# A change to a kernel

A Trainium2 kernel in Tile for eight cores. Each change is traced through the code before it is run; then its result is given, and at the end why.

## The inputs

From the reference program:

~~~python
D_MODEL = 1024
BATCH = 1
SEQ = 512
DEPTH = 1
GRID_W = 64
CTX_LEN = 256
HEAD_DIM = 64
ROPE_THETA = 10000.0
NORM_EPS = 1e-6
Q_BLOCK = 128
DIFF_HEADS = 4
DIFF_V_DIM = 2 * HEAD_DIM
DIFF_WIDTH = DIFF_HEADS * DIFF_V_DIM
GQA_Q_HEADS = 8
GQA_KV_HEADS = 2
GQA_GROUP = GQA_Q_HEADS // GQA_KV_HEADS
GQA_WIDTH = GQA_Q_HEADS * HEAD_DIM
MIX_WIDTH = DIFF_WIDTH + GQA_WIDTH
GQA_KV_WIDTH = GQA_KV_HEADS * HEAD_DIM
IN_COLS = 3 * DIFF_WIDTH + GQA_WIDTH + 2 * GQA_KV_WIDTH
_IN_SPLITS = (DIFF_WIDTH, 2 * DIFF_WIDTH, 3 * DIFF_WIDTH,
              3 * DIFF_WIDTH + GQA_WIDTH, 3 * DIFF_WIDTH + GQA_WIDTH + GQA_KV_WIDTH)
PEER_HEADS = 8
PEER_N_KEYS = 128
PEER_N_EXPERTS = PEER_N_KEYS * PEER_N_KEYS
PEER_QUERY_DIM = 256
PEER_HALF = PEER_QUERY_DIM // 2
PEER_TOPK = 16
PEER_CHUNK = 128
kernel_name = "hymba_diffattn_gqa_peer_dit"
_drawn_inputs = setup_float32
def setup_float32(seed: int = 0) -> dict:
    key = jax.random.key(0)
    ks = jax.random.split(key, 24)
    D = D_MODEL
    nrm = lambda k, shape, s: jax.random.normal(k, shape, jnp.float32) * s
    return {
        "x": nrm(ks[0], (BATCH, SEQ, D), 1.0),
        "c": nrm(ks[1], (BATCH, D), 1.0),
        "ctx": nrm(ks[2], (BATCH, CTX_LEN, D), 1.0),
        "c_ctx": nrm(ks[3], (D,), 1.0),
        "w_mod": nrm(ks[4], (DEPTH, D, 6 * D), 0.5 * D ** -0.5),
        "b_mod": nrm(ks[5], (DEPTH, 6 * D), 0.01),
        "norm1_g": 1.0 + nrm(ks[6], (DEPTH, D), 0.02),
        "norm2_g": 1.0 + nrm(ks[7], (DEPTH, D), 0.02),
        "w_in": nrm(ks[8], (DEPTH, D, IN_COLS), D ** -0.5),
        "w_out": nrm(ks[9], (DEPTH, MIX_WIDTH, D), MIX_WIDTH ** -0.5),
        "diff_lq1": nrm(ks[10], (DEPTH, HEAD_DIM), 0.1),
        "diff_lk1": nrm(ks[11], (DEPTH, HEAD_DIM), 0.1),
        "diff_lq2": nrm(ks[12], (DEPTH, HEAD_DIM), 0.1),
        "diff_lk2": nrm(ks[13], (DEPTH, HEAD_DIM), 0.1),
        "diff_subln_g": 1.0 + nrm(ks[14], (DEPTH, DIFF_V_DIM), 0.02),
        "gqa_q_norm_g": 1.0 + nrm(ks[15], (DEPTH, HEAD_DIM), 0.02),
        "gqa_k_norm_g": 1.0 + nrm(ks[16], (DEPTH, HEAD_DIM), 0.02),
        "peer_wq": nrm(ks[17], (DEPTH, D, PEER_HEADS * PEER_QUERY_DIM), D ** -0.5),
        "peer_subkeys": nrm(ks[18], (DEPTH, PEER_HEADS, 2, PEER_N_KEYS, PEER_HALF), PEER_HALF ** -0.5),
        "peer_u": nrm(ks[19], (DEPTH, PEER_N_EXPERTS, D), D ** -0.5),
        "peer_v": nrm(ks[20], (DEPTH, PEER_N_EXPERTS, D), (PEER_HEADS * PEER_TOPK) ** -0.5),
        "final_norm_g": 1.0 + nrm(ks[21], (D,), 0.02),
    }
def setup_float32(seed=0):
    import zlib
    import numpy as np
    out = dict(_drawn_inputs(seed))
    spreads = {}
    factors = {'b_mod': 5.908,
     'norm1_g': 8.0,
     'norm2_g': 8.0,
     'diff_lq1': 8.0,
     'diff_lq2': 4.989,
     'diff_subln_g': 8.0,
     'gqa_q_norm_g': 8.0,
     'gqa_k_norm_g': 8.0,
     'peer_wq': 3.715,
     'peer_subkeys': 3.704,
     'peer_u': 4.157,
     'peer_v': 3.704,
     'final_norm_g': 2.743}
    for name, (base, spread) in spreads.items():
        noise = np.random.default_rng([zlib.crc32(name.encode()), seed]).standard_normal(out[name].shape)
        drawn = base * np.exp(spread * noise) if base else spread * noise
        out[name] = __import__('jax').numpy.asarray(drawn.astype(out[name].dtype))
    for name, factor in factors.items():
        out[name] = (out[name] * factor).astype(out[name].dtype)
    return out
def setup_inputs():
    return {k: jnp.asarray(v).astype(jnp.bfloat16) for k, v in setup_float32(0).items()}
~~~

## The kernel

This version passes the check below. Parts that the changes do not touch are left out, as marked.

~~~python
import contextlib
import math
import ml_dtypes
import numpy as np
import concourse.bass as bass
from concourse import mybir
BF = mybir.dt.bfloat16
F16 = mybir.dt.float16
F32 = mybir.dt.float32
U32 = mybir.dt.uint32
I32 = mybir.dt.int32
AF = mybir.ActivationFunctionType
OP = mybir.AluOpType
AX = mybir.AxisListType
EPS = 1e-6
LIMIT = 172032
KEEP = ("x1T", "h2", "gfr", "qT", "wq")
def input_shard_spec():
    eight = ("core_a", "core_b", "hbm")
    return {
        "peer_wq": (None, None, eight),
        "peer_subkeys": (None, eight, None, None, None),
        "peer_u": (None, eight, None),
        "peer_v": (None, eight, None),
    }
def _rope_tables():
    half = 16
    freqs = 10000.0 ** (-np.arange(half, dtype=np.float32) / half)
    n = np.arange(512)
    rows, cols = n // 64, n % 64
    cos = np.zeros((512, 64), np.float32)
    sin = np.zeros((512, 64), np.float32)
    for axis, pos in enumerate((rows, cols)):
        ang = pos.astype(np.float32)[:, None] * freqs[None, :].astype(np.float32)
        c, s = np.cos(ang), np.sin(ang)
# ... lines 36 to 41 left out
def kernel(tc, ins, outs):
    nc = tc.nc
    V, S, P, T, SY = nc.vector, nc.scalar, nc.gpsimd, nc.tensor, nc.sync
# ... lines 45 to 55 left out
    iota = np.tile(np.arange(128, dtype=np.float32), (128, 1))
    iota16 = np.tile(np.repeat(np.arange(16, dtype=np.float32), 16), (128, 1))
# ... lines 58 to 62 left out
    with contextlib.ExitStack() as st:
# ... lines 64 to 67 left out
        def bank(shape, dt, name, tag="b"):
            return ps.tile(shape, dt, name=name, tag=tag, bufs=2)
        def bank2(name):
            return ps.tile([128, 1024], F32, name=name, tag="s2", bufs=2)
        held, freed = [], []
        def big(shape, dt, name):
            size = -(-int(np.prod(shape[1:])) * mybir.dt.size(dt) // 32) * 32
            if size <= 600 or name in KEEP:
                return fx.tile(shape, dt, name=name)
            spots = {0, LIMIT - size} | {b for _, b, _ in held} | {a - size for a, _, _ in held if a >= size}
            spots |= {e for pair in freed for e in pair}
            best = None
            for lo in spots:
                hi = lo + size
                if hi > LIMIT or any(a < hi and lo < b for a, b, _ in held):
                    continue
                age = max([n + 1 for n, (a, b) in enumerate(freed) if a < hi and lo < b], default=0)
                key = (age, lo if size > 2100 else -lo, lo)
                if best is None or key < best:
                    best = key
            assert best is not None, (name, size, sorted(held))
            lo = best[2]
            held.append((lo, lo + size, name))
            return cp.tile(shape, dt, name=name, offset=lo)
        def done(*names):
            for n in names:
                for h in [x for x in held if x[2] == n]:
                    held.remove(h)
                    freed.append(h[:2])
# ... lines 97 to 106 left out
        sem = list(cc.sems)
        def send(dst, src, i, **kw):
            inc = cc.remote_dma_broadcast_einops(dst, src, remote_sem=sem[i], **kw)
            cc.wait_inc(sem[i], inc, acquire=[dst])
        ms = tc.manual_schedule()
# ... lines 112 to 115 left out
        S.dma_start(out=rows[0:8, :], in_=ins["c"][0].rearrange("(k p) -> k p", p=128))
        S.dma_start(out=rows[8:16, :], in_=ins["c_ctx"][:].rearrange("(k p) -> k p", p=128))
        bcst_t = big([128, 1536], BF, "bcst_t")
        SY.dma_start(out=bcst_t[:, 0:128], in_=bcst_d[:, 0:128])
        wm1 = big([128, 8, 256], BF, "wm1")
        SY.dma_start(out=wm1[:], in_=ins["w_mod"][0].rearrange("(k p) n -> p k n", p=128)[:, :, bass.ds(pid * 256, 256)])
# ... lines 122 to 126 left out
        SY.dma_start(out=rows[64:72, :], in_=ins["norm1_g"][0].rearrange("(k p) -> k p", p=128))
        idb = bcst_t[:, 0:128]
        iofx = bcst_t[:, 128:384].rearrange("p (a k) -> p a k", a=16)
        rselb = bcst_t[:, 384:1408].rearrange("p (g f) -> p g f", g=8)
        ones = big([128, 128], BF, "ones")
        P.memset(ones[:], 1.0)
        epst = big([128, 1], F32, "epst")
        P.memset(epst[:], EPS)
        QL = big([128, 4, 2, 128], F16, "QL")
        P.memset(QL[:], 0.0)
        def rsqrt_mean(dst, src, n):
            S.activation(dst, src, AF.Ln, scale=1.0 / n, bias=epst[: dst.shape[0], :])
            S.activation(dst, dst, AF.Exp, scale=-0.5)
        rp = bank([128, 16], BF, "rp")
        T.transpose(rp[:], rows[0:16, :], idb[0:16, 0:16])
        cols = big([128, 81], F32, "cols")
        sg = big([128, 16], F32, "sg")
# ... lines 144 to 148 left out
        CV = big([128, 8, 2, 2], F16, "CV")
# ... lines 150 to 153 left out
        for j in range(2):
            for k in range(8):
                for h in range(2):
                    T.matmul(mps[:, j * 2 : j * 2 + 2], lhsT=wm1[:, k, j * 128 : (j + 1) * 128], rhs=CV[:, k, h, :],
                             start=(k == 0 and h == 0), stop=(k == 7 and h == 1))
        mine1 = big([128, 4], F32, "mine1")
        V.tensor_copy(mine1[:], mps[:])
# ... lines 161 to 168 left out
        idh = big([128, 128], F16, "idh")
        V.tensor_copy(idh[:], idb)
        rope = big([128, 2, 4, 64], F32, "rope")
        SY.dma_start(out=rope[:], in_=rope_d[:, :].rearrange("p (a q d) -> p a q d", a=2, q=4))
# ... lines 173 to 183 left out
        lamv = big([128, 4, 64], BF, "lamv")
        for i, n in enumerate(("diff_lq1", "diff_lk1", "diff_lq2", "diff_lk2")):
            SY.dma_start(out=lamv[:, i, :], in_=ins[n][0].partition_broadcast(128))
        xo = big([64, 1024], BF, "xo")
# ... lines 188 to 198 left out
        SY.dma_start(out=cst_t[:], in_=cst_d[:, :])
        SY.dma_start(out=bcst_t[:, 128:1536], in_=bcst_d[:, 128:1536])
        idf = cst_t[:, 0:128]
        blk8 = cst_t[:, 128:256]
        fgr = big([8, 128], BF, "fgr")
        SY.dma_start(out=fgr[:], in_=ins["final_norm_g"][:].rearrange("(k p) -> k p", p=128))
        xT = big([128, 8, 768], BF, "xT")
        ss = big([128, 6], F32, "ss")
        rs = big([128, 6], F32, "rs")
        def sq(q):
            junk = wk.tile([128, 1024], BF, name="junk", bufs=1)
            S.activation(junk[:], xn[q // 2][:, q % 2, :], AF.Square, accum_out=ss[:, q : q + 1])
        def xtrans(q):
            xp = bank([128, 8, 128], BF, "xp", tag="u")
            for k in range(8):
                T.transpose(xp[:, k, :], xn[q // 2][:, q % 2, k * 128 : (k + 1) * 128], idb)
            V.tensor_copy(xT[:, :, q * 128 : (q + 1) * 128], xp[:])
        for q in range(3):
            xtrans(q)
            sq(q)
        rp2 = bank([128, 72], BF, "rp2")
        T.transpose(rp2[:], rows[0:72, :], idb[0:72, 0:72])
        V.tensor_copy(cols[:, 16:72], rp2[:, 16:72])
        bm = cols[:, 16:64]
# ... lines 223 to 225 left out
        A = big([128, 8, 2], F32, "A")
        AH = big([128, 8, 2], F32, "AH")
        AL = big([128, 8, 2], F32, "AL")
        B = big([128, 8, 2], F32, "B")
        SH = big([128, 8, 2, 2], F16, "SH")
        bc2 = lambda t: t.unsqueeze(2).to_broadcast([128, 8, 2])
        V.tensor_add(A[:], M1[:, 8:16, :], bc2(bm[:, 8:16]))
        V.tensor_add(B[:], M1[:, 0:8, :], bc2(bm[:, 0:8]))
# ... lines 234 to 240 left out
        FH = [big([128, 8, 128], F16, f"FH{i}") for i in range(3)]
        FL = [big([128, 8, 128], F16, f"FL{i}") for i in range(3)]
        FV = [big([128, 8, 192], F16, f"FV{i}") for i in range(2)]
        def fold(i, c0, w, lo_acts):
            for k in range(8):
                V.tensor_scalar_mul(FH[i][:, k, :], wi[:, k, c0 : c0 + 128], AH[:, k, w : w + 1])
                if k in lo_acts:
                    S.activation(FL[i][:, k, :], wi[:, k, c0 : c0 + 128], AF.Copy, scale=AL[:, k, w : w + 1])
                else:
                    V.tensor_scalar_mul(FL[i][:, k, :], wi[:, k, c0 : c0 + 128], AL[:, k, w : w + 1])
        xtrans(3)
# ... lines 252 to 262 left out
        def shift(c0, c1):
            for k in range(8):
                T.matmul(shp[:, c0:c1], lhsT=SH[:, k, :, :].rearrange("p w h -> p (w h)"), rhs=wi[:, k, c0:c1], start=(k == 0), stop=(k == 7))
            S.copy(shw[:, 0, c0:c1], shp[:, c0:c1])
            V.tensor_sub(shw[:, 1, c0:c1], shp[:, c0:c1], shw[:, 0, c0:c1])
        def spread(dst, parts):
            for w, c0, c1, o in parts:
                for a in range(2):
                    T.matmul(dst[:, o : o + c1 - c0], lhsT=selt[:, w * 128 : (w + 1) * 128], rhs=shw[:, a, c0:c1], start=(a == 0), stop=(a == 1))
        CT = big([128, 2, 4, 2, 64], F32, "CT")
        ST = big([128, 2, 4, 2, 64], F32, "ST")
# ... lines 274 to 280 left out
        for g in (1, 0):
# ... lines 282 to 284 left out
            P.tensor_copy(ST[:, g, :, 0, :], rope[:, 1, :, :])
            P.tensor_mul(CT[:, g, :, 1, :], rope[:, 0, :, :], gkf[:, 0, g : g + 1, :].to_broadcast([128, 4, 64]))
            P.tensor_mul(ST[:, g, :, 1, :], rope[:, 1, :, :], gkf[:, 1, g : g + 1, :].to_broadcast([128, 4, 64]))
            if g == 1:
                for w in (1, 0):
                    P.tensor_mul(FV[w][:], wi[:, :, 256:448], A[:, :, w].unsqueeze(2).to_broadcast([128, 8, 192]))
        done("xn0", "xn1", "xn2", "rope")
        Y = big([128, 2, 4, 2, 64], F32, "Y")
        Yc = big([128, 2, 2, 64], F32, "Yc")
        VV = big([128, 6, 192], F16, "VV")
        ssg = big([128, 10], F32, "ssg")
        rsg = big([128, 10], F32, "rsg")
        Z = big([128, 2, 4, 2, 64], F32, "Z")
        t2 = big([128, 2, 4, 2, 64], F32, "t2")
        sqc = big([128, 2, 64], F32, "sqc")
        QH = big([128, 4, 2, 2, 64], F16, "QH")
        KN = big([128, 6, 2, 2, 64], F16, "KN")
        KT = [big([128, 768], F16, f"KT{hd}") for hd in range(2)]
        QHT = [big([128, 2, 512], F16, f"QT{hd}") for hd in range(2)]
        two_k, two_q = bank2("two_k"), bank2("two_q")
        PKx, PKc = two_k[:, 0:512], two_k[:, 512:768]
        PQ = two_q[:, 0:512]
        PV = [two_q[:, 512:896], None, None]
        def project(dst, q, parts):
            for n_, W_ in enumerate(parts):
                for k in range(8):
                    T.matmul(dst, lhsT=xT[:, k, q * 128 : (q + 1) * 128], rhs=W_[:, k, :],
                             start=(n_ == 0 and k == 0), stop=(n_ == len(parts) - 1 and k == 7))
        fh = lambda t: t.rearrange("p h d -> p (h d)")
        def split_k(sl, Zk):
            S.copy(KN[:, sl, :, 0, :], Zk)
            V.tensor_sub(KN[:, sl, :, 1, :], Zk, KN[:, sl, :, 0, :])
        def trans_k(lo, n):
            for hd in range(2):
                kp = bank([128, n * 128], F16, "kp", tag="u")
                for j in range(n):
                    T.transpose(kp[:, j * 128 : (j + 1) * 128], KN[:, lo + j, hd, :, :].rearrange("p a d -> p (a d)"), idh[:])
                (S.copy if hd == 0 else V.tensor_copy)(KT[hd][:, lo * 128 : (lo + n) * 128], kp[:])
        def split_q(sl):
            zf = Z[:, 0, sl, :, :].rearrange("p q h d -> p (q h) d")
            qh = QH[:, sl, :, :, :].rearrange("p q h a d -> p (q h) a d")
            S.copy(qh, zf.unsqueeze(2).to_broadcast([128, zf.shape[1], 2, 64]))
            V.tensor_sub(QL[:, sl, :, 0:64], Z[:, 0, sl, :, :], QH[:, sl, :, 0, :])
        def trans_q(a):
            for hd in range(2):
                qp = bank([128, 2, 256], F16, "qp", tag="u")
                for j in range(2):
                    T.transpose(qp[:, 0, j * 128 : (j + 1) * 128], QH[:, 2 * a + j, hd, :, :].rearrange("p a d -> p (a d)"), idh[:])
                    T.transpose(qp[:, 1, j * 128 : (j + 1) * 128], QL[:, 2 * a + j, hd, :], idh[:])
                (S.copy if hd == 0 else V.tensor_copy)(QHT[hd][:, :, a * 256 : (a + 1) * 256], qp[:])
        def rope_side(g, sl, o):
            n = sl.stop - sl.start
            f = lambda t: t[:, g, sl, :, :].rearrange("p q h d -> p (q h d)")
            hv = lambda t: f(t).rearrange("p (a h i) -> p a h i", h=2, i=16)
            sqx = wk.tile([128, 4, 64], F32, name="sqx", bufs=1)
# ... lines 340 to 346 left out
            Zg = Z[:, g, sl, 1, :]
            V.tensor_mul(Zg, Zg, rsg[:, o : o + n].unsqueeze(2).to_broadcast([128, n, 64]))
        shift(0, 128)
        for q in range(2):
            project(PKc[:, q * 128 : (q + 1) * 128], q, (FH[1], FL[1]))
        sk = bank([128, 256], F32, "sk")
        spread(sk, ((0, 0, 128, 0), (1, 0, 128, 128)))
        S.copy(shb_k[:].rearrange("p w n -> p (w n)"), sk[:])
        fold(2, 128, 0, (1, 3, 5, 7))
        for q in range(4):
# ... lines 357 to 366 left out
        for q in range(4):
            project(PQ[:, q * 128 : (q + 1) * 128], 2 + q, (FH[2], FL[2]))
            if q == 0:
                spread(sv, ((0, 128, 448, 0), (1, 256, 448, 320)))
                S.copy(shb_v[:], sv[:])
        for j in range(2):
            V.scalar_tensor_tensor(Yc[:, j, 1, :], Yc[:, j, 1, :], rsg[:, 8 + j : 9 + j], gkf[:, 0, 1, :], op0=OP.mult, op1=OP.mult)
# ... lines 374 to 376 left out
        def project_v(t):
            if t % 2 == 0 and t:
                PV[t // 2] = bank([128, 384], F32, "pv")
            project(PV[t // 2][:, (t % 2) * 192 : (t % 2 + 1) * 192], t, (FV[1 if t < 2 else 0],))
        def evac_v(t):
            o = 320 if t < 2 else 128
            V.scalar_tensor_tensor(VV[:, t, :], PV[t // 2][:, (t % 2) * 192 : (t % 2 + 1) * 192], rs[:, t : t + 1],
                                   shb_v[:, o : o + 192], op0=OP.mult, op1=OP.add)
# ... lines 385 to 403 left out
        def score(u):
            hd, q = u % 2, u // 2
            sp = bank2("sp")
            for a in range(2):
                lq = QHT[hd][:, a, q * 128 : (q + 1) * 128]
                T.matmul(sp[:, 0:512], lhsT=lq, rhs=KT[hd][:, 0:512], start=(a == 0), stop=(a == 1))
                T.matmul(sp[:, 512:768], lhsT=lq, rhs=KT[hd][:, 512:768], start=(a == 0), stop=(a == 1))
            nm = wk.tile([128, 1], F32, name="nm", bufs=4)
            V.tensor_reduce(nm[:], sp[:, 0:768], axis=AX.X, op=OP.max, negate=True)
            sm = wk.tile([128, 1], F32, name="sm", bufs=4)
            S.activation(pts[u % 4][:], sp[:, 0:768], AF.Exp, bias=nm[:], accum_out=sm[:])
            st_[u] = sm
        def ptrans(u):
            pt, pT = pts[u % 4], pTs[u % 3]
            pp = bank([128, 768], F16, "pp", tag="u")
            for kt in range(6):
                T.transpose(pp[:, kt * 128 : (kt + 1) * 128], pt[:, kt * 128 : (kt + 1) * 128], idh[:])
            V.tensor_copy(pT[:, 0:512], pp[:, 0:512])
            S.copy(pT[:, 512:768], pp[:, 512:768])
            V.reciprocal(st_[u][:], st_[u][:])
        def values(u):
            hd, q = u % 2, u // 2
            c0, c1 = (0, 128) if hd == 0 else (128, 192)
            op_ = bank([128, 128], F32, "op_")
            for kt in range(6):
                T.matmul(op_[:, 0 : c1 - c0], lhsT=pTs[u % 3][:, kt * 128 : (kt + 1) * 128], rhs=VV[:, kt, c0:c1], start=(kt == 0), stop=(kt == 5))
            S.activation(osb[:, q, c0:c1], op_[:, 0 : c1 - c0], AF.Copy, scale=st_[u][:])
        mps2 = None
        def mod2_part(j):
            for k in range(8):
                for h in range(2):
                    T.matmul(mps2[:, j : j + 1], lhsT=wm2[:, k, j * 128 : (j + 1) * 128], rhs=CV[:, k, h, 0:1],
                             start=(k == 0 and h == 0), stop=(k == 7 and h == 1))
        score(0)
        score(1)
        trans_q(1)
        for t in range(3):
            evac_v(t)
        score(2)
        ptrans(0)
        for t in range(3, 6):
            evac_v(t)
        score(3)
        ptrans(1)
        values(0)
        for u in range(4, 8):
            score(u)
            ptrans(u - 2)
            values(u - 3)
        for u in (6, 7):
            ptrans(u)
            values(u - 1)
        values(7)
        send(oR[:], osb[:].rearrange("p q d -> p (q d)"), 2, rearrange="R (S p) f -> S (R p) f")
        mps2 = bank([128, 4], F32, "mps2")
        for j in range(4):
            mod2_part(j)
        mine2 = big([128, 4], F32, "mine2")
        V.tensor_copy(mine2[:], mps2[:])
        send(mod2[:], mine2[:], 1, repeat="R p f -> S p R f")
        done("KN", "QH", "QL", "KT0", "KT1", "QT0", "QT1", "VV", "pt0", "pt1", "pt2", "pt3", "pT0", "pT1", "pT2")
        done("CT", "ST", "Y", "Yc", "Z", "t2", "sqc", "gkf", "shb_k", "shb_v", "wm2")
        u_src = ins["peer_u"][0].rearrange("(i p) d -> p i d", p=128)
        uT, uns = [], []
        def u_load(c, after=None):
            uT.append(big([128, 8, 256], BF, f"uT{c}"))
            uns.append(big([128, 2, 1024], BF, f"un{c}"))
            if after is not None:
                P.tensor_copy(uns[c][:, 0, 0:1], after)
            SY.dma_start(out=uns[c][:], in_=u_src[:, c * 2 : c * 2 + 2, :])
        def u_trans(i, eng, tag="u"):
            up = bank([128, 8, 128], BF, "up", tag=tag)
            for k in range(8):
                T.transpose(up[:, k, :], uns[i // 2][:, i % 2, k * 128 : (k + 1) * 128], idb)
            eng(uT[i // 2][:, :, (i % 2) * 128 : (i % 2 + 1) * 128], up[:])
            if i % 2 == 1:
                done(f"un{i // 2}")
        for c in range(4):
            u_load(c)
        rp3 = bank([128, 81], BF, "rp3")
        T.transpose(rp3[:], rows[0:81, :], idb[0:81, 0:81])
        V.tensor_copy(cols[:, 72:81], rp3[:, 72:81])
        n2 = cols[:, 72:80]
        sub = cols[:, 80:81]
        lpr = big([128, 2, 64], F32, "lpr")
        lv = lamv[:].rearrange("p (a b) d -> p a b d", b=2)
        V.tensor_mul(lpr[:], lv[:, :, 0, :], lv[:, :, 1, :])
        ls = big([128, 2], F32, "ls")
        V.tensor_reduce(ls[:], lpr[:], axis=AX.X, op=OP.add)
        S.activation(ls[:], ls[:], AF.Exp)
        nlam = big([128, 1], F32, "nlam")
        lam_init = 0.8 - 0.6 * math.exp(0.0)
        V.tensor_sub(nlam[:], ls[:, 1:2], ls[:, 0:1])
        V.tensor_scalar_add(nlam[:], nlam[:], -lam_init)
        subg = big([128, 1], F32, "subg")
        V.tensor_scalar_mul(subg[:], sub, 1.0 - lam_init)
        xoT = big([128, 8, 64], BF, "xoT")
        xop = bank([128, 8, 64], BF, "xop")
        for k in range(8):
            T.transpose(xop[:, k, :], xo[:, k * 128 : (k + 1) * 128], idb[0:64, 0:64])
        V.tensor_copy(xoT[:], xop[:])
        m2 = big([128, 32], F32, "m2")
        V.tensor_add(m2[:], mod2[:].rearrange("p r f -> p (r f)"), bm[:, 16:48])
        g1, B2, g2 = m2[:, 0:8], m2[:, 8:16], m2[:, 24:32]
        A2 = big([128, 8], F32, "A2")
        V.scalar_tensor_tensor(A2[:], m2[:, 16:24], 1.0, n2, op0=OP.add, op1=OP.mult)
        skT = big([128, 2, 128], BF, "skT")
        skp = bank([128, 2, 128], BF, "skp")
        for a in range(2):
            T.transpose(skp[:, a, :], skn[:, a, :], idb)
        V.tensor_copy(skT[:], skp[:])
        u_trans(0, S.copy)
        oRv = oR[:].rearrange("p (q d) -> p q d", q=4)
        dp = bank([128, 4, 128], F16, "dp")
        gp = bank([128, 4, 64], F32, "gp")
        idv = idh[:].rearrange("p (r s t) -> p r s t", r=4, s=2)
        for q in range(4):
            T.transpose(dp[:, q, :], oRv[:, q, 0:128], idh[:])
        for s in range(2):
            for q in range(4):
                T.matmul(gp[s * 64 : (s + 1) * 64, q, :], lhsT=oRv[:, q, 128:192], rhs=idv[:, :, s, :], start=True, stop=True)
        dpv = dp[:].rearrange("p q (h s t) -> p q h s t", h=4, s=2)
        OT = big([128, 8, 4, 16], F16, "OT")
        nl1 = big([128, 4, 4, 16], F32, "nl1")
        V.tensor_scalar_mul(nl1[:].rearrange("p h q t -> p q h t"), dpv[:, :, :, 1, :], nlam[:])
        od = big([128, 4, 4, 16], F32, "od")
        V.tensor_add(od[:].rearrange("p h q t -> p q h t"), nl1[:].rearrange("p h q t -> p q h t"), dpv[:, :, :, 0, :])
        S.copy(OT[:, 4:8, :, :].rearrange("p r q t -> p q r t"), gp[:].rearrange("p q (r t) -> p q r t", r=4))
        sqd = big([128, 256], BF, "sqd")
        odf = od[:].rearrange("p h q t -> p (h q t)")
        V.tensor_mul(sqd[:], odf, odf)
        dsp = bank([128, 256], F32, "dsp")
        T.matmul(dsp[:], lhsT=ones[:], rhs=sqd[:], start=True, stop=True)
        xps_ = bank([128, 8, 64], F32, "xps_")
        def out_proj(dt, kk, first, last):
            T.matmul(xps_[:, dt, :], lhsT=wo[:, kk, dt * 128 : (dt + 1) * 128], rhs=OT[:, kk, :, :].rearrange("p q t -> p (q t)"),
                     start=first, stop=last)
        u_trans(1, V.tensor_copy)
        for c in range(4, 8):
            u_load(c, od[:, 0, 0, 0:1])
        rsd = big([128, 256], F32, "rsd")
        rsqrt_mean(rsd[:], dsp[:], 128)
        V.scalar_tensor_tensor(OT[:, 0:4, :, :].rearrange("p h q t -> p (h q t)"), odf, subg[:],
                               rsd[:], op0=OP.mult, op1=OP.mult)
        for dt in range(8):
            for kk in (4, 5, 6, 7, 0, 1, 2, 3):
                out_proj(dt, kk, kk == 4, kk == 3)
        u_trans(2, S.copy)
        x1T = big([128, 8, 64], F32, "x1T")
        sq1 = big([128, 8, 64], BF, "sq1")
        xa = big([128, 8, 64], F32, "xa")
        halves = [slice(0, 4), slice(4, 8)]
        for hs in halves:
            V.tensor_mul(x1T[:, hs, :], xps_[:, hs, :], g1[:, hs].unsqueeze(2).to_broadcast([128, 4, 64]))
            V.tensor_add(x1T[:, hs, :], x1T[:, hs, :], xoT[:, hs, :])
            S.activation(sq1[:, hs, :], x1T[:, hs, :], AF.Square)
        V.tensor_mul(xa[:], x1T[:], A2[:].unsqueeze(2).to_broadcast([128, 8, 64]))
        s1p = bank([128, 64], F32, "s1p")
        for k in range(8):
            T.matmul(s1p[:], lhsT=ones[:], rhs=sq1[:, k, :], start=(k == 0), stop=(k == 7))
        rs2 = big([128, 64], F32, "rs2")
        rsqrt_mean(rs2[:], s1p[:], 1024)
        V.tensor_mul(xa[:], xa[:], rs2[:].unsqueeze(1).to_broadcast([128, 8, 64]))
        h2 = big([128, 8, 64], F16, "h2")
        V.tensor_add(h2[:], xa[:], B2.unsqueeze(2).to_broadcast([128, 8, 64]))
        done("wo", "osb", "xoT", "OT", "nl1", "od", "sqd", "rsd", "sq1", "xa", "xo")
        send(hT[:], h2[:].rearrange("p k t -> p (k t)"), 3, repeat="R p f -> S p R f")
        iox = big([128, 128, 16], BF, "iox")
        P.tensor_copy(iox[:], bcst_t[:, 1408:1536].unsqueeze(2).to_broadcast([128, 128, 16]))
        ebase = big([128, 16], F32, "ebase")
        P.memset(ebase[:], math.e)
        act = big([128, 4, 16, 128], BF, "act")
        x1g = big([128, 4, 128], F32, "x1g")
        xpg = bank([128, 4, 128], F32, "xpg")
        xst = big([128, 4, 16, 8], F32, "xst")
        P.tensor_copy(xst[:], x1T[:].rearrange("p g (q t) -> p q t g", q=4))
        for q in range(4):
            T.transpose(xpg[:, q, :], xst[:, q, :, :].rearrange("p t g -> p (t g)"), idf)
        V.tensor_copy(x1g[:], xpg[:])
        fgp = bank([128, 8], BF, "fgp")
        T.transpose(fgp[:], fgr[:], idb[0:8, 0:8])
        fgc = big([128, 8], F32, "fgc")
        V.tensor_copy(fgc[:], fgp[:])
        gfr = big([128, 2, 128], F32, "gfr")
        gfp = bank([128, 2, 128], F32, "gfp")
        for a, src in enumerate((g2, fgc[:])):
            rep = big([128, 16, 8], F32, f"rep{a}")
            P.tensor_copy(rep[:], src.unsqueeze(1).to_broadcast([128, 16, 8]))
            T.transpose(gfp[:, a, :], rep[:].rearrange("p t g -> p (t g)"), idf)
        V.tensor_copy(gfr[:], gfp[:])
        for i in range(3, 7):
            u_trans(i, S.copy if i % 2 == 0 else V.tensor_copy)
        def hk(k):
            return hT[:, :, k * 64 : (k + 1) * 64]
        qT = big([128, 2, 4, 8, 16], F16, "qT")
        for a in range(2):
            qp_ = bank([128, 8, 4, 16], F32, "qp_")
            for k in range(8):
                T.matmul(qp_[:], lhsT=wq[:, k, a * 128 : (a + 1) * 128], rhs=hk(k), start=(k == 0), stop=(k == 7))
            (S.copy if a else V.tensor_copy)(qT[:, a, :, :, :].rearrange("p q r t -> p r q t"), qp_[:])
        scs, parts = {}, {}
        def route_scores(q):
            sc = bank([128, 2, 128], F32, "sc")
            for a in range(2):
                T.matmul(sc[:, a, :], lhsT=qT[:, a, q, :, :].rearrange("p r t -> p (r t)"), rhs=skT[:, a, :], start=True, stop=True)
            scs[q] = sc
        def route_top(q):
            sc = scs[q]
            v16 = wk.tile([128, 2, 16], F32, name="v16")
            ix = wk.tile([128, 2, 16], U32, name="ix")
            for a in range(2):
                w1 = wk.tile([128, 128], F32, name="w1")
                V.max(v16[:, a, 0:8], sc[:, a, :])
                V.max_index(ix[:, a, 0:8], v16[:, a, 0:8], sc[:, a, :])
                V.match_replace(w1[:], in_to_replace=v16[:, a, 0:8], in_values=sc[:, a, :], imm_value=-3e38)
                V.max(v16[:, a, 8:16], w1[:])
                V.max_index(ix[:, a, 8:16], v16[:, a, 8:16], w1[:])
            ixf = wk.tile([128, 2, 16], BF, name="ixf")
            V.tensor_copy(ixf[:], ix[:])
            cand = wk.tile([128, 16, 16], F32, name="cand")
            V.tensor_tensor(cand[:], v16[:, 0, :].unsqueeze(2).to_broadcast([128, 16, 16]),
                            v16[:, 1, :].unsqueeze(1).to_broadcast([128, 16, 16]), op=OP.add)
            cf = cand[:].rearrange("p a b -> p (a b)")
            best = wk.tile([128, 16], F32, name="best")
            pos = wk.tile([128, 16], U32, name="pos")
            w2 = wk.tile([128, 256], F32, name="w2")
            V.max(best[:, 0:8], cf)
            V.max_index(pos[:, 0:8], best[:, 0:8], cf)
            V.match_replace(w2[:], in_to_replace=best[:, 0:8], in_values=cf, imm_value=-3e38)
            V.max(best[:, 8:16], w2[:])
            V.max_index(pos[:, 8:16], best[:, 8:16], w2[:])
            ex = wk.tile([128, 16], F32, name="ex")
            zs = wk.tile([128, 1], F32, name="zs")
            V.tensor_scalar(ex[:], best[:], best[:, 0:1], None, op0=OP.subtract)
            P.tensor_tensor(ex[:], ebase[:], ex[:], op=OP.pow)
            ab = wk.tile([128, 2, 16], U32, name="ab")
            V.tensor_scalar(ab[:, 0, :], pos[:], 4, None, op0=OP.logical_shift_right)
            V.tensor_scalar(ab[:, 1, :], pos[:], 15, None, op0=OP.bitwise_and)
            abf = wk.tile([128, 2, 16], BF, name="abf")
            V.tensor_copy(abf[:], ab[:])
            ct = wk.tile([128, 3, 16], BF, name="ct")
            eq = wk.tile([128, 2, 16, 16], BF, name="eq")
            V.tensor_tensor(eq[:], abf[:].unsqueeze(2).to_broadcast([128, 2, 16, 16]),
                            iofx.unsqueeze(1).to_broadcast([128, 2, 16, 16]), op=OP.is_equal)
            V.tensor_mul(eq[:], eq[:], ixf[:].unsqueeze(3).to_broadcast([128, 2, 16, 16]))
            with nc.allow_low_precision("key indices below 128 are exact in bf16"):
                V.tensor_reduce(ct[:, 0:2, :], eq[:].rearrange("p c a k -> p c k a"), axis=AX.X, op=OP.add)
            parts[q] = ct, ex, zs
        def route_gate(q):
            ct, ex, zs = parts[q]
            V.tensor_reduce(zs[:], ex[:], axis=AX.X, op=OP.add)
            V.reciprocal(zs[:], zs[:])
            V.tensor_scalar_mul(ct[:, 2, :], ex[:], zs[:])
        def route_send(q):
            ct = parts[q][0]
            tp = bank([16, 3, 128], BF, "tp")
            for a in range(3):
                T.transpose(tp[:, a, :], ct[:, a, :], idb)
            cto = wk.tile([16, 3, 128], BF, name="cto", bufs=4)
            V.tensor_copy(cto[:], tp[:])
            send(cr[q][:], cto[:], 4 + q, rearrange="R k c (S t) -> S (R k) c t")
        hot = {}
        def one_hot(q):
            At = big([128, 128, 16], BF, f"At{q}")
            Bt = big([128, 128, 16], BF, f"Bt{q}")
            bc = lambda c: cr[q][:, c, :].unsqueeze(1).to_broadcast([128, 128, 16])
            V.tensor_tensor(Bt[:], iox[:], bc(1), op=OP.is_equal)
            V.tensor_tensor(At[:], iox[:], bc(0), op=OP.is_equal)
            hot[q] = At, Bt, big([128, 8, 16, 16], BF, f"Gs{q}")
        def one_hot_gate(q):
            At = hot[q][0]
            V.tensor_tensor(At[:], At[:], cr[q][:, 2, :].unsqueeze(1).to_broadcast([128, 128, 16]), op=OP.mult)
        def gates(q, half, n, tag):
            At, Bt, Gs = hot[q]
            for g in range(half * 8, half * 8 + 8, n):
                gps = bank2("gps")[:].rearrange("p (t f) -> p t f", t=8) if n == 8 else bank([128, 4, 128], F32, "gps4", tag="u")[:]
                for t in range(n):
                    T.matmul(gps[:, t, :], lhsT=Bt[:, :, g + t], rhs=At[:, :, g + t], start=True, stop=True)
                S.copy(Gs[:, :, :, g : g + n].rearrange("p s i t -> p t (s i)"), gps)
            if half:
                send(Gr[q][:], Gs[:].rearrange("p s i t -> p s (i t)"), 8 + q, rearrange="R p S f -> S p R f")
                done(f"At{q}", f"Bt{q}", f"Gs{q}")
        vt = []
        v_src = ins["peer_v"][0].rearrange("(i p) d -> p i d", p=128)
        def expert_in(i):
            ap_ = bank([128, 8, 4, 16], F32, "ap_", tag="u")
            for k in range(8):
                T.matmul(ap_[:], lhsT=uT[i // 2][:, k, (i % 2) * 128 : (i % 2 + 1) * 128], rhs=hk(k), start=(k == 0), stop=(k == 7))
            S.activation(act[:, :, i, :].rearrange("p q (r t) -> p r q t", t=16), ap_[:], AF.Gelu)
            if i % 2 == 0:
                t = big([128, 2, 1024], BF, f"vt{i // 2}")
                S.copy(t[:, 0, 0:1], act[:, 0, i, 0:1])
                SY.dma_start(out=t[:], in_=v_src[:, i : i + 2, :])
                vt.append(t)
            else:
                done(f"uT{i // 2}")
        Ws = {}
        def weigh(q, lo, hi):
            if lo == 0:
                Ws[q] = big([128, 16, 128], BF, f"W{q}")
            V.tensor_mul(Ws[q][:, lo:hi, :].rearrange("p i (r t) -> p i r t", t=16),
                         act[:, q, lo:hi, :].rearrange("p i (r t) -> p i r t", t=16),
                         Gr[q][:].rearrange("p r (i t) -> p i r t", t=16)[:, lo:hi])
        route_scores(0)
        route_scores(1)
        route_top(0)
        route_gate(0)
        for i in range(16):
            if i < 9:
                u_trans(7 + i, S.copy, "s2")
            expert_in(i)
            if i == 3:
                route_send(0)
                route_top(1)
                one_hot(0)
                route_gate(1)
                one_hot_gate(0)
            if i == 7:
                route_scores(2)
                route_send(1)
                route_top(2)
                one_hot(1)
                route_gate(2)
                one_hot_gate(1)
            if i in (8, 9):
                gates(0, i - 8, 8, "s2")
            if i == 11:
                route_scores(3)
                route_send(2)
                weigh(0, 0, 8)
                route_top(3)
                one_hot(2)
                route_gate(3)
            if i in (12, 13):
                gates(1, i - 12, 8, "s2")
        S.preload_act_table_set("natural_log_exp_and_others")
        weigh(0, 8, 16)
        one_hot_gate(2)
        ysum = {}
        def finish_sum(q):
            rp_ = bank([128, 128], F32, "rp_")
            for g in range(8):
                T.matmul(rp_[:], lhsT=rselb[:, g, :], rhs=pr[q][g // 4][:, g % 4 * 128 : (g % 4 + 1) * 128], start=(g == 0), stop=(g == 7))
            y = wk.tile([128, 128], F32, name="y")
            V.tensor_mul(y[:], rp_[:], gfr[:, 0, :])
            V.tensor_add(y[:], y[:], x1g[:, q, :])
            ysq = wk.tile([128, 128], F32, name="ysq")
            ys = wk.tile([128, 1], F32, name="ys")
            S.activation(ysq[:], y[:], AF.Square, accum_out=ys[:])
            ysum[q] = y, ys
        def finish_norm(q):
            y, ys = ysum[q]
            yp = bank([128, 1], F32, "yp")
            T.matmul(yp[:], lhsT=blk8, rhs=ys[:], start=True, stop=True)
            yr_s = wk.tile([128, 1], F32, name="yr_s")
            rsqrt_mean(yr_s[:], yp[:], 1024)
            yo = wk.tile([128, 128], BF, name="yo")
            V.scalar_tensor_tensor(yo[:], y[:], yr_s[:], gfr[:, 1, :], op0=OP.mult, op1=OP.mult)
            send(yr[q][:], yo[:], 20 + q, repeat="R (p g) f -> S (R p) (g f)", sizes={"g": 8})
            SY.dma_start(out=out[0, q * 128 : (q + 1) * 128, :], in_=yr[q][:])
        for q in range(4):
            vp = bank2("vp")
            pb = wk.tile([128, 1024], BF, name="pb")
            for h in range(2):
                for i in range(16):
                    if i == 8:
                        if q == 0 and h == 0:
                            route_send(3)
                        if q == 0 and h == 1:
                            one_hot(3)
                            one_hot_gate(3)
                        if q and h:
                            finish_norm(q - 1)
                    T.matmul(vp[:, h * 512 : (h + 1) * 512], lhsT=Ws[q][:, i, :], rhs=vt[i // 2][:, i % 2, h * 512 : (h + 1) * 512], start=(i == 0), stop=(i == 15))
                V.tensor_copy(pb[:, h * 512 : h * 512 + 256], vp[:, h * 512 : h * 512 + 256])
                S.copy(pb[:, h * 512 + 256 : (h + 1) * 512], vp[:, h * 512 + 256 : (h + 1) * 512])
                send(pr[q][h][:], pb[:, h * 512 : (h + 1) * 512], 12 + 2 * q + h, rearrange="R (S p) f -> S (R p) f")
                if q == 0:
                    for half in range(2):
                        gates(2 + h, half, 4, "u")
                    if h == 0:
                        weigh(1, 0, 16)
                if h == 0 and q:
                    finish_sum(q - 1)
                    if q < 3:
                        weigh(q + 1, 0, 16)
        finish_sum(3)
        finish_norm(3)
        ms.__exit__(None, None, None)
~~~

## The check

Each version is built for the chip and then run in the instruction-level simulator with its race detector on. The run must end, and the outputs must be finite and agree with the reference within bounds. A version can fail by a data race, a semaphore race, a deadlock, NaN or inf, wrong values, a read of memory that it has not written, or a refusal by the build. The simulator fills memory that was never written with NaN and refuses most reads of bytes that still belong to an earlier tile. Tile gives a tile its slot at its first write; tiles of one tag take their slots in the order in which the code first writes them, while other ready work may be reordered; a deadlock over slots is found when the kernel is built.

## Change 1, to the kernel above

~~~diff
--- before.py
+++ after.py
@@ -463,6 +463,10 @@
         send(mod2[:], mine2[:], 1, repeat="R p f -> S p R f")
         done("KN", "QH", "QL", "KT0", "KT1", "QT0", "QT1", "VV", "pt0", "pt1", "pt2", "pt3", "pT0", "pT1", "pT2")
         done("CT", "ST", "Y", "Yc", "Z", "t2", "sqc", "gkf", "shb_k", "shb_v", "wm2")
+        iox = big([128, 128, 16], BF, "iox")
+        P.tensor_copy(iox[:], bcst_t[:, 1408:1536].unsqueeze(2).to_broadcast([128, 128, 16]))
+        ebase = big([128, 16], F32, "ebase")
+        P.memset(ebase[:], math.e)
         u_src = ins["peer_u"][0].rearrange("(i p) d -> p i d", p=128)
         uT, uns = [], []
         def u_load(c, after=None):
@@ -505,6 +509,13 @@
         m2 = big([128, 32], F32, "m2")
         V.tensor_add(m2[:], mod2[:].rearrange("p r f -> p (r f)"), bm[:, 16:48])
         g1, B2, g2 = m2[:, 0:8], m2[:, 8:16], m2[:, 24:32]
+        fgp = bank([128, 8], BF, "fgp")
+        T.transpose(fgp[:], fgr[:], idb[0:8, 0:8])
+        fgc = big([128, 8], F32, "fgc")
+        V.tensor_copy(fgc[:], fgp[:])
+        reps = [big([128, 16, 8], F32, f"rep{a}") for a in range(2)]
+        for a, src in enumerate((g2, fgc[:])):
+            P.tensor_copy(reps[a][:], src.unsqueeze(1).to_broadcast([128, 16, 8]))
         A2 = big([128, 8], F32, "A2")
         V.scalar_tensor_tensor(A2[:], m2[:, 16:24], 1.0, n2, op0=OP.add, op1=OP.mult)
         skT = big([128, 2, 128], BF, "skT")
@@ -552,11 +563,13 @@
         x1T = big([128, 8, 64], F32, "x1T")
         sq1 = big([128, 8, 64], BF, "sq1")
         xa = big([128, 8, 64], F32, "xa")
+        xst = big([128, 4, 16, 8], F32, "xst")
         halves = [slice(0, 4), slice(4, 8)]
         for hs in halves:
             V.tensor_mul(x1T[:, hs, :], xps_[:, hs, :], g1[:, hs].unsqueeze(2).to_broadcast([128, 4, 64]))
             V.tensor_add(x1T[:, hs, :], x1T[:, hs, :], xoT[:, hs, :])
             S.activation(sq1[:, hs, :], x1T[:, hs, :], AF.Square)
+        P.tensor_copy(xst[:], x1T[:].rearrange("p g (q t) -> p q t g", q=4))
         V.tensor_mul(xa[:], x1T[:], A2[:].unsqueeze(2).to_broadcast([128, 8, 64]))
         s1p = bank([128, 64], F32, "s1p")
         for k in range(8):
@@ -568,31 +581,19 @@
         V.tensor_add(h2[:], xa[:], B2.unsqueeze(2).to_broadcast([128, 8, 64]))
         done("wo", "osb", "xoT", "OT", "nl1", "od", "sqd", "rsd", "sq1", "xa", "xo")
         send(hT[:], h2[:].rearrange("p k t -> p (k t)"), 3, repeat="R p f -> S p R f")
-        iox = big([128, 128, 16], BF, "iox")
-        P.tensor_copy(iox[:], bcst_t[:, 1408:1536].unsqueeze(2).to_broadcast([128, 128, 16]))
-        ebase = big([128, 16], F32, "ebase")
-        P.memset(ebase[:], math.e)
         act = big([128, 4, 16, 128], BF, "act")
+        for i in range(3, 7):
+            u_trans(i, S.copy if i % 2 == 0 else V.tensor_copy)
         x1g = big([128, 4, 128], F32, "x1g")
         xpg = bank([128, 4, 128], F32, "xpg")
-        xst = big([128, 4, 16, 8], F32, "xst")
-        P.tensor_copy(xst[:], x1T[:].rearrange("p g (q t) -> p q t g", q=4))
         for q in range(4):
             T.transpose(xpg[:, q, :], xst[:, q, :, :].rearrange("p t g -> p (t g)"), idf)
         V.tensor_copy(x1g[:], xpg[:])
-        fgp = bank([128, 8], BF, "fgp")
-        T.transpose(fgp[:], fgr[:], idb[0:8, 0:8])
-        fgc = big([128, 8], F32, "fgc")
-        V.tensor_copy(fgc[:], fgp[:])
         gfr = big([128, 2, 128], F32, "gfr")
         gfp = bank([128, 2, 128], F32, "gfp")
-        for a, src in enumerate((g2, fgc[:])):
-            rep = big([128, 16, 8], F32, f"rep{a}")
-            P.tensor_copy(rep[:], src.unsqueeze(1).to_broadcast([128, 16, 8]))
-            T.transpose(gfp[:, a, :], rep[:].rearrange("p t g -> p (t g)"), idf)
+        for a in range(2):
+            T.transpose(gfp[:, a, :], reps[a][:].rearrange("p t g -> p (t g)"), idf)
         V.tensor_copy(gfr[:], gfp[:])
-        for i in range(3, 7):
-            u_trans(i, S.copy if i % 2 == 0 else V.tensor_copy)
         def hk(k):
             return hT[:, :, k * 64 : (k + 1) * 64]
         qT = big([128, 2, 4, 8, 16], F16, "qT")
@@ -673,14 +674,14 @@
         def one_hot_gate(q):
             At = hot[q][0]
             V.tensor_tensor(At[:], At[:], cr[q][:, 2, :].unsqueeze(1).to_broadcast([128, 128, 16]), op=OP.mult)
-        def gates(q, half, n, tag):
+        def gates(q, part, n):
             At, Bt, Gs = hot[q]
-            for g in range(half * 8, half * 8 + 8, n):
+            for g in range(part * n, part * n + n, n):
                 gps = bank2("gps")[:].rearrange("p (t f) -> p t f", t=8) if n == 8 else bank([128, 4, 128], F32, "gps4", tag="u")[:]
                 for t in range(n):
                     T.matmul(gps[:, t, :], lhsT=Bt[:, :, g + t], rhs=At[:, :, g + t], start=True, stop=True)
                 S.copy(Gs[:, :, :, g : g + n].rearrange("p s i t -> p t (s i)"), gps)
-            if half:
+            if part == 16 // n - 1:
                 send(Gr[q][:], Gs[:].rearrange("p s i t -> p s (i t)"), 8 + q, rearrange="R p S f -> S p R f")
                 done(f"At{q}", f"Bt{q}", f"Gs{q}")
         vt = []
@@ -726,16 +727,17 @@
                 route_gate(2)
                 one_hot_gate(1)
             if i in (8, 9):
-                gates(0, i - 8, 8, "s2")
+                gates(0, i - 8, 8)
             if i == 11:
                 route_scores(3)
-                route_send(2)
                 weigh(0, 0, 8)
                 route_top(3)
                 one_hot(2)
                 route_gate(3)
             if i in (12, 13):
-                gates(1, i - 12, 8, "s2")
+                gates(1, i - 12, 8)
+            if i == 12:
+                route_send(2)
         S.preload_act_table_set("natural_log_exp_and_others")
         weigh(0, 8, 16)
         one_hot_gate(2)
@@ -766,23 +768,19 @@
             pb = wk.tile([128, 1024], BF, name="pb")
             for h in range(2):
                 for i in range(16):
-                    if i == 8:
-                        if q == 0 and h == 0:
-                            route_send(3)
-                        if q == 0 and h == 1:
-                            one_hot(3)
-                            one_hot_gate(3)
-                        if q and h:
-                            finish_norm(q - 1)
+                    if i % 4 == 0 and 0 < 2 * q + h < 3:
+                        gates(2 + q, i // 4, 4)
+                    if i == 12 and q == 0:
+                        (route_send if h == 0 else weigh)(*((3,) if h == 0 else (1, 0, 16)))
+                    if i == 8 and q and h:
+                        finish_norm(q - 1)
                     T.matmul(vp[:, h * 512 : (h + 1) * 512], lhsT=Ws[q][:, i, :], rhs=vt[i // 2][:, i % 2, h * 512 : (h + 1) * 512], start=(i == 0), stop=(i == 15))
                 V.tensor_copy(pb[:, h * 512 : h * 512 + 256], vp[:, h * 512 : h * 512 + 256])
                 S.copy(pb[:, h * 512 + 256 : (h + 1) * 512], vp[:, h * 512 + 256 : (h + 1) * 512])
                 send(pr[q][h][:], pb[:, h * 512 : (h + 1) * 512], 12 + 2 * q + h, rearrange="R (S p) f -> S (R p) f")
-                if q == 0:
-                    for half in range(2):
-                        gates(2 + h, half, 4, "u")
-                    if h == 0:
-                        weigh(1, 0, 16)
+                if q == 0 and h == 1:
+                    one_hot(3)
+                    one_hot_gate(3)
                 if h == 0 and q:
                     finish_sum(q - 1)
                     if q < 3:
~~~

### Trace

1. The hunks, in the diff's order.
 - (a) `iox` (4096 B) and `ebase` (64 B), with their two Pool writes, move up to just after the two `done(...)` lines.
 - (b) `fgp` (tag `b`), `fgc` and both `rep` tiles move up to after `m2`. The reps become the list `reps`.
 - (c) `xst` (4·16·8·4 = 2048 B) is made and written before `xa`.
 - (d) `u_trans(3..6)` now comes before the `xpg` transposes. The gfr loop reads `reps[a]`.
 - (e) `gates(q, half, n, tag)` becomes `gates(q, part, n)`, with the send at `part == 16 // n - 1`.
 - (f) `route_send(2)` leaves the `i == 11` group and goes to `i == 12`.
 - (g) In the last loop `gates(2)`, `gates(3)`, `weigh(1)`, `route_send(3)` and `one_hot(3)` move.

2. Hunk (a). `iox` reads `bcst_t[:, 1408:1536]`, which is written by `SY.dma_start(out=bcst_t[:, 128:1536], ...)` much earlier. `ebase` is written before `P.tensor_tensor(ex[:], ebase[:], ...)`. Both are SBUF operands on Pool, which is legal. Could `iox` land on bytes still in use? `big` picks a span that is not in `held`, and the names just released (`KN`, `VV`, `pt*` and the rest) have no later reader in the printed lines. The total held here cannot be formed because several allocations are left out. The growth is one 4096 B tile while `wo` and the un tiles are live.

3. Hunk (b). `fgp` is a `b` bank between `xop` and `skp`. Its only reader is `V.tensor_copy(fgc[:], fgp[:])`, directly after it. The slot therefore returns before `dp` and `gp` need one. `fgr` and `idb` have been loaded by then. `g2` is a slice of `m2`, which V has written, and it is the source of `reps[0]`. `reps[1]` reads `fgc[:]` after its V copy. Each rep is 16·8·4 = 512 B, below 600, so it goes to `fx` under its own name and the two do not share a slot. The Pool reads are of SBUF only. The names close.

4. Hunk (c). `P.tensor_copy(xst[:], x1T...)` follows both passes of the `halves` loop, so all eight k of `x1T` are written. `x1T` is in `KEEP`, and the `done("wo", ...)` list names neither it nor `xst`. Order on Pool: the copy waits for V's writes. The shape is `p g (q t) -> p q t g`, giving [128,4,16,8], which matches `xst`.

5. Hunk (d). `u_trans(3..6)` uses tag `u`, while `xpg` and `gfp` use `b`. The sources are uns[1], uns[2], uns[3]; for i = 3 the index is 1, half 1, and after i = 3 and i = 5 `un1` and `un2` are released. All three were loaded by `u_load(0..3)`. `i = 6` is uns[3], half 0. No reader of those un tiles sits after their `done`. `gfp[:, a, :]` is written for a = 0 and 1 before `gfr` is copied. Nothing fails here.

6. Hunk (e). For n = 8, `gates(0, 0, 8)` runs g in range(0, 8, 8), which is g = 0. `gates(0, 1, 8)` runs g = 8, and part 1 equals 16//8 − 1 = 1, so it sends. For n = 4, part p runs g = 4p only, and part 3 sends. Four parts cover columns 0, 4, 8 and 12, each with a 4-wide `Gs` slice, so all 16 columns of `Gs` are written before the send. `gps4` is [128,4,128] F32 = 2048 B, one bank. Each matmul in it has start and stop set, so the `first_mm` bit clearing described by the Trainium skill (PSUM) does not disturb data already written.

7. Hunk (g), q = 0. For h = 0, `2*q+h` = 0, so no gates run. At i = 12 `(route_send if h == 0 else weigh)(3)` sends cr[3]. For h = 1 the value is 1, so `gates(2, 0..3, 4)` runs at i = 0, 4, 8, 12, and Gr[2] is sent at i = 12. After it in the same trip comes `weigh(1, 0, 16)`, whose Gr[1] was sent by `gates(1, 1, 8)` at expert i = 13. After the h = 1 send come `one_hot(3)` and `one_hot_gate(3)`; cr[3] was acquired in `route_send(3)`, an earlier half.

8. Hunk (g), q = 1 to 3. For q = 1, h = 0 the value is 2, so `gates(3, 0..3, 4)` runs, with hot[3] made at the end of q = 0. Then `finish_sum(0)` and `weigh(2)` follow, with Gr[2] received at q = 0. For q = 2, h = 0 the value is 4, so no gates run; `weigh(3)` reads Gr[3], received at q = 1. For q = 3 no weigh runs. `Ws[1]` exists before q = 1 reads it. All of these reads come after their receives.

9. Hunk (f): who writes `cr[2]` before `one_hot(2)` reads it? The writer is in `route_send(2)`: `send(cr[q][:], cto[:], 4 + q, ...)`, which for q = 2 issues the remote broadcast and then `cc.wait_inc(sem[6], inc, acquire=[dst])`. The group at i = 11 now runs `route_scores(3)`, `weigh(0, 0, 8)`, `route_top(3)`, `one_hot(2)`, `route_gate(3)`. `one_hot(2)` makes
 `V.tensor_tensor(Bt[:], iox[:], bc(1), op=OP.is_equal)` and the same for At, with `bc` reading `cr[2][:, c, :]`. `route_send(2)` now runs in trip i = 12, after `gates(1, 0, 8)`. So the read stands one trip before the only printed write.

10. Compare the neighbours. q = 0: at i = 3 `route_send(0)` comes before `one_hot(0)`. q = 1: at i = 7 `route_send(1)` comes before `one_hot(1)`. q = 3: step 7, sent first. Only q = 2 is reversed. The removed line took `wait_inc(sem[6], ...)` and its acquire with it, and nothing left in the i = 11 group waits on that semaphore.

11. Could a peer's data land in time anyway? Each core's send of `cto` follows its own `V.tensor_copy(cto[:], tp[:])`, and that copy is behind `one_hot(2)` in the same core's VectorE program under `tc.manual_schedule()`. The Trainium skill (PSUM) states that VectorE's queue is strict FIFO. A core's own part of cr[2] is therefore sent after its own read has been issued. Since every core has the same order, cr[2] holds nothing from this core, and the others are equally late apart from skew. The allocation of `cr` is among the left-out lines. No printed line fills cr[2] before this, and each `cr[q]` is a separate receive buffer.

12. Which symptom comes first? The two compares read never-written SBUF. A later incoming remote write, unordered against them, would also be a race, but the unwritten read precedes it on every schedule without large skew. If the compares ran on NaN, `is_equal` would give zeros, so wrong gates would follow only later.

13. Side check of `route_send(2)` after `route_top(3)`: `ct` of q = 2 and of q = 3 now overlap in `wk`, whose default buffer count is left out. The transposes of ct2 on TensorE do not wait for ct3, so no cycle shows in the printed lines.

14. Weighing: hunks (a) to (e) and (g) close in the printed lines, apart from the unformed space total. Hunk (f) leaves `one_hot(2)` reading `cr[2]` before it is received, which holds on every schedule. The forecast is a read of memory that was never written; a race report on the same bytes is the runner-up.

Verdict before the run: it reads memory that it has not written, or goes out of bounds (chance of passing: 3 in 100).

### Result

The version read memory that it had not written, or went out of bounds.

~~~text
concourse.bass_interp.WorkerFailure: Worker process crashed during simulation: 1 (exit code 1), 3 (exit code 1), 4 (exit code 1), 5 (exit code 1), 7 (exit code 1), 8 (exit code 1)
Worker 1 raised RuntimeError: Attempt to read data for sbuf tensor cr2_112 (id: 12) accessed memory that's uninitialized
(The other workers' errors are in this exception's `raised`, and on stderr.)
~~~

## Trying a fix

Step 9 found it: the uninitialized `cr2_112` that Worker 1 reports is `cr[2]`, read by `one_hot(2)` at i = 11, before `route_send(2)` at i = 12. The send has to come first. Restoring only its line leaves every `big` placement alone; delaying `one_hot(2)` would not.

~~~diff
--- before.py
+++ after.py
@@ -731,4 +731,5 @@
             if i == 11:
                 route_scores(3)
+                route_send(2)
                 weigh(0, 0, 8)
                 route_top(3)
@@ -737,6 +738,4 @@
             if i in (12, 13):
                 gates(1, i - 12, 8)
-            if i == 12:
-                route_send(2)
         S.preload_act_table_set("natural_log_exp_and_others")
         weigh(0, 8, 16)
~~~

The receive into `cr[2]` is announced before both compares, so they wait for its count. The kernel before the change had this order of `sc`, `tp` and `ct` tiles at i = 11, and `big` is called in the order that already built. The other hunks stay. The risk is a second fault in the moved `gates`, `weigh` or `one_hot(3)` calls that the early stop hid, though their receives all precede their reads. A pass is likely. Chance of passing: 90 in 100.

The patched version passed the check.

The pass confirms that the compares now wait for the count on `cr[2]`. The fault is cured, not hidden; the version was not run on a chip. The patch gives up hunk (f); hunks (a) to (e) and (g) passed together, none tested alone. The "would not" of the try is firmer than shown: delaying `one_hot(2)` puts its `big` calls behind `vt6`'s, but a changed placement is only likely. It was also a place to mend, untried here.

## Why change 1 failed

The deciding rule is settled for the eight-core tools: `cc.wait_inc(sem[i], inc, acquire=[dst])` by default executes nothing. Of this core's reads and writes of the acquired buffer, only the later ones wait. Before the change, `route_send(2)` stood ahead of both compares.

A chip would be harmed too (not run): nothing in the code holds the compares until the data for `cr[2]` has arrived, and this core's own slice leaves only after them on VectorE's in-order queue, so at least that slice's one-hots come from stale bytes.

The trace in hindsight. Step 9 decided it by asking who writes `cr[2]` before `one_hot(2)`; step 10 confirmed that only q = 2 is reversed, and step 11 closed the escape that data might arrive anyway. Step 1(c) is off in a detail that decides nothing: the `big` call for `xst` follows the one for `xa`, and only the write of `xst` comes before the write of `xa`.

Worker 1's message, the only one printed, shows the unwritten read of step 12 as the symptom that came first there. The race that step 12 names cannot arise in this form in the patched version, where the compares follow the send.

The failing version reached the simulator, so it had built. That settles two doubts that rested on left-out lines: its tiles found room (step 2), and `route_send(2)` after `route_top(3)` caused no deadlock over the slots of `ct` (step 13). The patched version returns to the earlier order and so does not exercise step 13.

To carry over. When a change moves a send with its `wait_inc(..., acquire=[dst])` later, list every read of `dst` that needs the received data, and every write of it that must follow the receive. Check that each still stands after the `wait_inc` in program order, since of this core's reads and writes of `dst` only the later ones wait for the count.
